# A change to a kernel

A Trainium2 kernel in raw Bass. Each change is traced through the code before it is run; then its result is given, and at the end why.

## The inputs

From the reference program:

~~~python
D_MODEL = 1024
BATCH = 1
SEQ = 512
DEPTH = 1
CHUNK = 64
EPS = 1e-6
SSD_WIDTH = D_MODEL // 2
SSD_HEAD_DIM = 64
SSD_HEADS = SSD_WIDTH // SSD_HEAD_DIM
SSD_GROUPS = 2
SSD_HEADS_PER_GROUP = SSD_HEADS // SSD_GROUPS
SSD_STATE = 128
CONV_WIDTH = 4
SSD_CONV_CH = SSD_WIDTH + 2 * SSD_GROUPS * SSD_STATE
DIFF_WIDTH = D_MODEL - SSD_WIDTH
DIFF_HEADS = 4
DIFF_VDIM = DIFF_WIDTH // DIFF_HEADS
DIFF_QKDIM = DIFF_VDIM // 2
ROPE_DIM = DIFF_QKDIM // 4
ROPE_THETA = 500000.0
Q_BLOCK = 128
QK_COLS = DIFF_HEADS * 2 * DIFF_QKDIM
SPLITS = (SSD_WIDTH,
          SSD_WIDTH + SSD_CONV_CH,
          SSD_WIDTH + SSD_CONV_CH + SSD_HEADS,
          SSD_WIDTH + SSD_CONV_CH + SSD_HEADS + QK_COLS,
          SSD_WIDTH + SSD_CONV_CH + SSD_HEADS + 2 * QK_COLS)
IN_COLS = SPLITS[-1] + DIFF_WIDTH
MIX_WIDTH = SSD_WIDTH + DIFF_WIDTH
PEER_HEADS = 8
N_KEYS = 128
N_EXPERTS = N_KEYS * N_KEYS
PEER_KEY_DIM = 256
PEER_HALF = PEER_KEY_DIM // 2
PEER_TOPK = 16
def setup_inputs(seed: int = 0) -> dict:
    key = jax.random.key(seed)
    ks = jax.random.split(key, 24)
    f32 = jnp.float32
    nrm = lambda k, shape, sc: jax.random.normal(k, shape, f32) * sc
    L = DEPTH
    dt0 = jnp.exp(jax.random.uniform(ks[5], (L, SSD_HEADS), f32) * (math.log(0.1) - math.log(0.001)) + math.log(0.001))
    return {
        'x': nrm(ks[0], (BATCH, SEQ, D_MODEL), 1.0),
        'mix_norm_w': 1.0 + nrm(ks[1], (L, D_MODEL), 0.05),
        'w_in': nrm(ks[2], (L, D_MODEL, IN_COLS), D_MODEL ** -0.5),
        'conv_w': nrm(ks[3], (L, CONV_WIDTH, SSD_CONV_CH), CONV_WIDTH ** -0.5),
        'conv_b': nrm(ks[4], (L, SSD_CONV_CH), 0.02),
        'dt_bias': dt0 + jnp.log(-jnp.expm1(-dt0)),
        'a_log': jnp.log(jax.random.uniform(ks[6], (L, SSD_HEADS), f32, 1.0, 16.0)),
        'd_skip': 1.0 + nrm(ks[7], (L, SSD_HEADS), 0.1),
        'ssd_norm_w': 1.0 + nrm(ks[8], (L, SSD_WIDTH), 0.05),
        'q_norm_w': 1.0 + nrm(ks[9], (L, DIFF_QKDIM), 0.05),
        'k_norm_w': 1.0 + nrm(ks[10], (L, DIFF_QKDIM), 0.05),
        'lambda_q1': nrm(ks[11], (L, DIFF_QKDIM), 0.1),
        'lambda_k1': nrm(ks[12], (L, DIFF_QKDIM), 0.1),
        'lambda_q2': nrm(ks[13], (L, DIFF_QKDIM), 0.1),
        'lambda_k2': nrm(ks[14], (L, DIFF_QKDIM), 0.1),
        'subln_w': 1.0 + nrm(ks[15], (L, DIFF_VDIM), 0.05),
        'w_out': nrm(ks[16], (L, MIX_WIDTH, D_MODEL), MIX_WIDTH ** -0.5),
        'ffn_norm_w': 1.0 + nrm(ks[17], (L, D_MODEL), 0.05),
        'peer_w_q': nrm(ks[18], (L, D_MODEL, PEER_HEADS * PEER_KEY_DIM), D_MODEL ** -0.5),
        'peer_sub_keys': nrm(ks[19], (L, PEER_HEADS, 2, N_KEYS, PEER_HALF), PEER_HALF ** -0.5),
        'peer_u': nrm(ks[20], (L, N_EXPERTS, D_MODEL), D_MODEL ** -0.5),
        'peer_v': nrm(ks[21], (L, N_EXPERTS, D_MODEL), 0.5),
    }
def setup_inputs(seed=0):
    import zlib
    import numpy as np
    out = dict(_drawn_inputs(seed))
    spreads = {}
    factors = {}
    for name, (base, spread) in spreads.items():
        noise = np.random.default_rng([zlib.crc32(name.encode()), seed]).standard_normal(out[name].shape)
        drawn = base * np.exp(spread * noise) if base else spread * noise
        out[name] = __import__('jax').numpy.asarray(drawn.astype(out[name].dtype))
    for name, factor in factors.items():
        out[name] = (out[name] * factor).astype(out[name].dtype)
    return out
~~~

## The kernel

This version passes the check below. Parts that the changes do not touch are left out, as marked.

~~~python
import math
import numpy as np
import concourse.bass as bass
from concourse import mybir
from contextlib import ExitStack
F32 = mybir.dt.float32
I32 = mybir.dt.int32
U32 = mybir.dt.uint32
ALU = mybir.AluOpType
ACT = mybir.ActivationFunctionType
AXX = mybir.AxisListType.X
P = 128
SEQ, DM = 512, 1024
NB = SEQ // P
KC = DM // P
HALF = 512
SSDW, HD, NH, NG, NST = 512, 64, 8, 2, 128
HPG = NH // NG
CONVW, CONVC = 4, 1024
CB = CONVC // P
DH, QKD, VD = 4, 64, 128
RD = 8
EPS = 1e-6
LAMBDA_INIT = 0.8 - 0.6 * math.exp(-0.3 * 0)
PH, TOPK, NKEY, NEXP = 8, 16, 128, 128 * 128
NSLOT = PH * TOPK
NEG = -3.0e38
NHALFW = 4
RING = 5
LAG = 44
MORE = 8
HB = NB // 2
HT = HB * P
UNIT = 2 * TOPK
NUNIT = HB * NSLOT // UNIT
NTOK = 4
NGRP = HT // NTOK
FIRSTJ = 64
LATE = 5
ACT_FROM = 0, 0
COL_Z, COL_XBC, COL_DT, COL_Q, COL_K, COL_V = 0, 512, 1536, 1544, 2056, 2568
IN_TILES = (COL_XBC, COL_XBC + 512, COL_Z, COL_Q, COL_K, COL_V)
R_DTB, R_ALOG, R_D, R_QN, R_KN, R_L = 0, 8, 16, 24, 88, 152
NROW = R_L + 4 * 64
C_ID, C_IOTA, C_TRI, C_COS, C_SIN = 0, 128, 256, 384, 384 + NB * RD
NCONST = C_SIN + NB * RD
V_MIX, V_SSD, V_SUB, V_CW, V_CB = 0, 8, 12, 13, 13 + CB * CONVW
V_FIRST = V_CB + CB
V_FFN = V_FIRST + TOPK
NCOLP = V_FFN + KC
COVER = (0, 2, 16), (2, 4, 8), (4, 8, 4), (8, 16, 2)
NCAND = sum((end - first) * n for first, end, n in COVER)
FIRST_OF = [sum((min(a, end) - first) * n for first, end, n in COVER if first < a) for a in range(TOPK)]
def bc(ap, axis, n):
    a = ap.unsqueeze(axis)
    shape = list(a.shape)
    shape[axis] = n
    return a.broadcast_to(shape)
# ... lines 59 to 76 left out
def work_order():
    on = lambda names, b: [(n, b) for n in names.split()]
    many = lambda name, first, end: [(name, i) for i in range(first, end)]
    stream = row_stream()
    place = [0]
    def rows(m):
        out = []
        while place[0] < len(stream) and (m or stream[place[0]][0] not in ("ru", "rv")):
            item = stream[place[0]]
            m -= item[0] in ("ru", "rv")
            out.append(item)
            place[0] += 1
        return out
    place_of_row = lambda: sum(kind in ("ru", "rv") for kind, _ in stream[:place[0]])
# ... lines 91 to 94 left out
    o += on("k2", 0) + on("v", 1) + many("qt", 0, 4)
    def attention(first, end, after, between):
        out = on("A", first) + on("A", first + 1) + between[:1] + on("c", first) + between[1:]
        for i in range(first, end):
# ... lines 99 to 115 left out
    def second_attention(first, end, after, between):
        out = on("m A", first) + on("m A", first + 1) + on("E", first) + between[:1] + on("c", first) + between[1:]
        for i in range(first, end):
            out += on("B", i)
            if first < i + 1 < end - 1:
                out += on("E", i + 1)
            if i + 1 < end:
                out += on("c", i + 1)
            if i + 2 < end:
                out += on("m A", i + 2)
            then = after.get(i, [])
            if i == 13:
                out += then[:1] + on("E", 15) + on("N", 2) + then[1:2] + on("n2", 2) + on("C", i) + then[2:]
            elif i > 13:
                out += then[:1] + on("C", i)
                out += on("nq", i // DH) if i == 15 else []
                out += then[1:]
            else:
                out += on("C", i)
                out += on("nq", i // DH) if i == 11 else []
                out += then
        return out
    after = {i: many("x", 9 + i, min(10 + i, 16)) for i in range(8)}
# ... lines 139 to 143 left out
    def pick(n):
        b, q = n // 4, n % 4
        return many("r", b * PH + 2 * q, b * PH + 2 * q + 2) + on("y yc", n)
# ... lines 147 to 149 left out
    o += on("v", 2) + on("q2", 1) + on("v", 3) + rows(2) + on("S2", 3) + many("qt", 6, 8) + on("S3", 3) + rows(1)
    at_start = many("W", 8, 9) + rows(2)
    first, second, keys, columns = pick(1)
    between = {9: [first], 10: [second], 11: [keys], 12: [columns] + rows(1)}
    after = {}
    for i in range(8, 16):
        after[i] = many("W", i + 1, min(i + 2, 16)) + (between[i] if i in between else rows({8: 3, 13: 1, 14: 3, 15: 0}[i]))
    after[15] = on("T", 2)
    after[15] += rows(2) + on("N n2", 3) + rows(2) + on("R0", 2) + on("T", 3) + rows(4) + on("R0", 3) + rows(5) + on("R1 Q", 2)
    after[15] += rows(4) + on("F", 2) + rows(1) + on("R1 Q", 3) + many("K", 4, 6) + on("F", 3) + on("U", 2) + many("K", 6, 8) + on("U", 3) + many("kc", 6, 8) + rows(7)
    o += second_attention(8, 16, after, at_start)
    o += many("W", 16, 20) + many("K", 8, 10) + pick(2) + rows(7) + many("W", 20, 24) + many("K", 10, 12)
    o += rows(12) + many("W", 24, 28) + many("K", 12, 14) + pick(3) + rows(9) + many("W", 28, 32) + on("gl", 0) + many("K", 14, 16)
    cost = {"r": 4.9, "y": 4.6, "yc": 4.0, "ru": 1.22, "rv": 1.25, "e": 0.0, "hg": 0.0, "H": 0.2, "w": 0.6, "ws": 1.0, "sel": 0.0, "oh": 1.0}
    work = []
    for n in (9, 11, 13, 15):
# ... lines 166 to 196 left out
    o += on("gm", NGRP - 1) + on("gw", NKEY - 1)
    first, second, keys, columns = pick(LATE)
    o += rows(2) + [first] + rows(2) + [second] + rows(1) + [keys] + rows(1) + [columns]
    for n in range(LATE + 1, NUNIT):
        first, second, keys, columns = pick(n)
        o += rows(14) + [first] + rows(14) + [second] + rows(12) + [keys] + rows(6) + [columns] + rows(18)
    o += rows(NSLOT * 2 * HB) + many("fin", 0, 2)
    return o
def block_program(nc, x, x_t, w_in, w_dt, w_out, w_q, keys_t, u, u_t, v, rows, ffn_w, cols, consts, out, away, x_kept):
    ctx = ExitStack()
    with ctx:
        def sb(name, shape, dt=F32):
            return ctx.enter_context(nc.sbuf_tensor(name, shape, dt))
        def sem(name):
            return ctx.enter_context(nc.semaphore(name))
        X = sb("X", [P, NB, DM])
        Y = sb("Y", [P, NB, DM])
        T8 = sb("T8", [P, 2, KC, HT])
        BIG = sb("BIG", [P, NKEY * HT])
        place = [0]
        first_of = {}
        def part(n, name=None):
            if name:
                first_of[name] = place[0]
            place[0] += n
            return BIG[:, place[0] - n:place[0]]
        W = part(NHALFW * 4 * HALF).rearrange("p (a n) -> p a n", a=NHALFW)
        XBC = part(CB * (HT + CONVW - 1), "XBC").rearrange("p (c n) -> p c n", c=CB)
        ROWS = part(NROW)
        ONES = part(P)
        TRIC = part(NCONST - 2 * P)
        Q2F = part(2 * PH * HT)
        Q2 = Q2F.rearrange("p (a n) -> p a n", n=HT)
        XC = Q2F[:, 0:CB * HT].rearrange("p (c n) -> p c n", c=CB)
        Z = Q2F[:, CB * HT:CB * HT + 2 * HALF].rearrange("p (b n) -> p b n", b=2)
        Q = Q2F[:, CB * HT + 2 * HALF:].rearrange("p (b n) -> p b n", b=2)
        K = part(2 * HALF, "K").rearrange("p (b n) -> p b n", b=2)
        QT = part(DH * HT, "QT").rearrange("p (h n) -> p h n", h=DH)
        DABF = part(DM)
        DAB = DABF.rearrange("p (h n) -> p h n", n=P)
        FW = DABF
        SEGF = part(DM, "SEG")
        SEG = SEGF.rearrange("p (g n) -> p g n", g=NG)
        AT = SEGF[:, 0:SEQ]
        DTT = SEGF[0:NH, 0:SEQ]
        PPF = part(4 * HALF, "PP")
        PP = PPF.rearrange("p (a j n) -> p a j n", a=2, j=2)
        XS, XDT, XDTE = PPF[:, 0:SSDW], PPF[:, SSDW:2 * SSDW], PPF[:, 2 * SSDW:3 * SSDW]
        BM = PPF[:, 3 * SSDW:3 * SSDW + NG * NST]
        CBM = PPF[:, 3 * SSDW + NG * NST:].rearrange("p (g n) -> p g n", g=NG)
        ST = part(SSDW, "ST")
        TMP = part(2 * HALF).rearrange("p (a n) -> p a n", a=2)
        FREEJ = -(-place[0] // HT)
        place[0] = FREEJ * HT
        SCA0 = part(4 * HALF).rearrange("p (a n) -> p a n", a=4)
        V = part(NB * HALF, "V").rearrange("p (b n) -> p b n", b=NB)
        KT = part(DH * SEQ).rearrange("p (h n) -> p h n", h=DH)
        SCA1 = part(4 * HALF).rearrange("p (a n) -> p a n", a=4)
        SC = [SCA0, SCA1, V, KT]
        SCR = BIG[:, place[0]:]
        SCRJ = place[0] // HT
        HBUF = BIG[:, :].rearrange("p (j t) -> p j t", t=HT)
        ISELS = SCR[:, 1152:1664].rearrange("p (b j k) -> p b j k", b=HB, j=2)
        CONST = sb("CONST", [P, 2 * P])
        COLS = sb("COLS", [P, NCOLP])
        IDENT = CONST[:, C_ID:C_ID + P]
        IOTA = CONST[:, C_IOTA:C_IOTA + NKEY]
        TRI = TRIC[:, 0:P]
        COS, SIN = TRIC[:, P:P + NB * RD], TRIC[:, P + NB * RD:P + 2 * NB * RD]
        SS = sb("SS", [P, 8 * NB])
        DT = sb("DT", [P, NB, NH])
        DTS = sb("DTS", [P, 6, NB * NH])
        DA = sb("DA", [P, NB, NH])
        ACS = sb("ACS", [P, NB, 2 * NH])
        EACS = sb("EACS", [P, NB, NH])
        DTE = sb("DTE", [P, NB, NH])
        CD = sb("CD", [P, NB, NH])
        AH = sb("AH", [P, NH])
        UV = sb("UV", [P, RING, DM])
        SMALL = sb("SMALL", [P, 64])
        TOPV = SMALL[:, 32:64].rearrange("p (j k) -> p j k", j=2)
        MX = sb("MX", [P, 2, 2])
        NMX = sb("NMX", [P, 2, 2])
        SUMS = sb("SUMS", [P, DH * NB, 2])
        RS = sb("RS", [P, 3, DH])
        NSQ = sb("NSQ", [P, NB, NG + DH])
        LAM = sb("LAM", [P, 6])
        LT = TMP[:, 0, 0:QKD]
        DIAG = TMP[:, 0, 0:2 * P].rearrange("p (b n) -> p b n", n=P)
        XW = Y[:, 0:2, :].rearrange("p b (c n) -> p (b c) n", n=HT)
        NORM0 = TMP[:, 1, 0:HT]
        SQT = Q2F[:, 0:KC * HT].rearrange("p (c n) -> p c n", n=HT)
        WC = sb("WC", [P, 8])
        G = sb("G", [P, NB, NSLOT])
        IDX = sb("IDX", [P, HB, NSLOT], I32)
        H = sb("H", [P, 2, UNIT])
        HG = sb("HG", [P, 2, UNIT])
        KT3 = sb("KT3", [P, 4, HT])
        SQ = KT3[:, :, :].rearrange("p (b a) n -> p b (a n)", b=2)
        SC_BACK = T8[:, 1].rearrange("p c n -> p (c n)").rearrange("p (a n) -> p a n", a=4)
# ... lines 297 to 299 left out
            def part(n):
                place[0] += n
                return m[:, place[0] - n:place[0]]
# ... lines 303 to 310 left out
        KEYS_A = Q2F[:, 0:PH * NKEY].rearrange("p (a n) -> p a n", n=NKEY)
        KEYS = Y[:, HB:NB, :].rearrange("p b (a n) -> p (b a) n", n=NKEY)
        ONEHOT = X[:, HB:NB, :].rearrange("p q (a i k) -> p q a i k", a=2, i=NTOK)
        STREAM = [T8[:, 0, 0:4, :].rearrange("p c n -> p (c n)"), T8[:, 0, 4:8, :].rearrange("p c n -> p (c n)"),
                  Y[:, HB, :], Y[:, HB + 1, :]]
        NS = len(STREAM)
        def u_place(j):
            return X[:, j, :] if j in (2, 3) else STREAM[j % NS]
        BANKS = ctx.enter_context(nc.psum_tensor("BANKS", [P, 8, HALF], F32))
        PS = [BANKS[:, i, :] for i in range(8)]
# ... lines 321 to 330 left out
        dt_step, dt_act, da_ready = sem("dt_step"), sem("dt_act"), sem("da_ready")
        dab_ready, ssd_in, ssd_in_free, seg_full, seg_ready, seg_exp = (sem(n) for n in (
            "dab_ready", "ssd_in", "ssd_in_free", "seg_full", "seg_ready", "seg_exp"))
        m_ready, xdt_ready, y_full, yoff_full, st_full, y_free, st_ready, y_sq = (sem(n) for n in (
            "m_ready", "xdt_ready", "y_full", "yoff_full", "st_full", "y_free", "st_ready", "y_sq"))
        qk_ready, qk_sq = sem("qk_ready"), sem("qk_sq")
        ut_full, ut_done = sem("ut_full"), sem("ut_done")
        sc_full, mx_ready, exp_done, at_ready, att_full, att_done, pv_full, o_sq = (sem(n) for n in (
            "sc_full", "mx_ready", "exp_done", "at_ready", "att_full", "att_done", "pv_full", "o_sq"))
        yrs_half, yrs_done = sem("yrs_half"), sem("yrs_done")
        res_full, res_free = sem("res_full"), sem("res_free")
        q2_full, q2_done, ks_full, ks_done = (sem(n) for n in ("q2_full", "q2_done", "ks_full", "ks_done"))
        chosen, g_raw, g_exp, idx_ready = (sem(n) for n in ("chosen", "g_raw", "g_exp", "idx_ready"))
# ... lines 344 to 355 left out
        ORDER = work_order()
        nth = lambda names: {s: i for i, s in enumerate(s for s in ORDER if s[0] in names)}
        JOB = {s: n for s, n in nth(("x", "dt", "acs", "z", "q", "k", "v", "qt")).items()}
        fills = [s for s in JOB if s[0] == "x" and s[1] >= CB]
        JOB = {s: n for n, s in enumerate(s for s in JOB if s not in fills)}
        NORMS, TURNS, ROOTS = nth(("N", "F")), nth(("T",)), nth(("q1", "k1", "N"))
        SQUARES, RES = nth(("qs", "ks")), nth(("R0", "R1"))
        ROWSEQ = nth(("ru", "rv"))
        KW, JS, done = {}, {}, [0, 0]
        for step, i in ORDER:
# ... lines 366 to 371 left out
        WEIGHED = {j: n for n, j in enumerate(j for j in range(NKEY) if KW[j])}
        COPIED = {g: n for n, g in enumerate(g for g in range(NGRP) if JS[g] < NKEY)}
        kind_of = lambda n: 2 if n >= NUNIT else int(n >= LATE)
        CHOSEN = nth(("r",))
        EXPS = nth(("e",))
        DENSE = {t: m for m, t in enumerate(t for t in ORDER if t[0] == "y" and t[1] >= NUNIT)}
        RAW = {n: m for m, n in enumerate(n for step, n in ORDER if step == "y" and ("e", n) in EXPS)}
        POS = {s: i for i, s in enumerate(ORDER)}
        rows_until = lambda step: sum(s[0] in ("ru", "rv") for s in ORDER[:POS[step]])
        FIRST_V = rows_until(("gm", NGRP - 1))
        def spaces():
            in_use = {"K": RING + 3, "ST": RING + 3, "QT": RING + 4, "SEG": RING + 5, "PP": RING + 5, "V": RING + 6}
            def opened(step, name, at, guard, end):
                first = RING + at // DM if name == "XBC" else rows_until(step) + in_use[name] + 1
                return first_of[name] + at, first, guard, end
# ... lines 387 to 397 left out
        SPACES = spaces()
        LAST_IN = {}
# ... lines 400 to 421 left out
        PLACES = ring_places()
        CLOSED = {}
# ... lines 424 to 428 left out
        def row_place(s):
            k, _, _, at, _ = PLACES[s]
            return UV[:, k, :] if k < RING else BIG[:, at:at + DM]
        def q_at(half, hj):
            return hj if half else PH + hj % PH
        def abs_count(g):
            return sum(NTOK - ACT_FROM[i % 2] for i in range(g))
        def y_count(kind, b):
            return 1 + NORMS[("NF"[kind - 1], b)]
        def turned(b):
            return (t_done, 2 * KC + TURNS[("T", b)] + 1), (t_late, TURNS[("T", b)] + 1)
        def t_count(b):
            return 2 * TURNS[("T", b)]
        v_bank = lambda b: 1 if b == NB - 1 else 2
        w_bank = lambda i: 0 if PH <= i < 2 * PH else i % 2 + 2 * (i in (16, 17))
        def T_BANK(kind, b):
            return {(1, 1): 4, (1, 3): 4, (2, 2): 6, (2, 3): 4}.get((kind, b), 0)
        drained = lambda name, b: JOB[(name, b)] + 1
        in_x, zqkv = [w_in[0], w_in[1]], [w_in[i] for i in range(2, 6)]
        wo = [w_out[0], w_out[1]]
        wq = [w_q[i] for i in range(4)]
# ... lines 450 to 457 left out
        WDT = K[:, 0, 0:KC * NH]
        block = ctx.enter_context(nc.Block())
        @block.sync
        def _(sp):
            def load(b):
                sp.dma_start(X[:, b, :], x[b * P:(b + 1) * P, :]).then_inc(ld_x[b], 16)
            def load_tile(n, mat):
                for half in range(2):
                    s = (2 * n + half) % NHALFW
                    sp.dma_start(W[:, s, :], mat[half]).then_inc(w_full[s], 16)
            sp.dma_start(COLS[:], cols).then_inc(ld_cols, 16)
            sp.dma_start(T8[:, 0, 0:2], x_t[:, 0, 0:2]).then_inc(ld_t_first, 16)
            sp.dma_start(W[:, 0, 0:2 * HALF], tiles[0][0][:, 0:2 * HALF]).then_inc(w_first, 16)
            sp.dma_start(T8[:, 0, 2:4], x_t[:, 0, 2:4]).then_inc(ld_t[0], 16)
            sp.dma_start(T8[:, 0, 4:8], x_t[:, 0, 4:8]).then_inc(ld_t_upper, 16)
            sp.dma_start(W[:, 0, 2 * HALF:], tiles[0][0][:, 2 * HALF:]).then_inc(w_full[0], 16)
            sp.dma_start(W[:, 1, :], tiles[0][1]).then_inc(w_full[1], 16)
            load(2)
            load(3)
            sp.dma_start(CONST[:], consts[:, 0:2 * P]).then_inc(ld_id, 16)
            sp.dma_start(T8[:, 1], x_t[:, 1]).then_inc(ld_t[1], 16)
            sp.dma_start(WDT, w_dt).then_inc(ld_par, 16)
            sp.dma_start(TRIC, consts[:, 2 * P:NCONST]).then_inc(ld_par, 16)
            sp.dma_start(ROWS, rows).then_inc(ld_par, 16)
            for n, mat in enumerate(tiles):
                if n == 0:
# ... lines 484 to 490 left out
                if n == 18:
                    sp.wait_ge(yoff_full, NB - 1)
                    sp.dma_start(KEYS_A, keys_t[:, PH:2 * PH, :]).then_inc(ld_keys, 16)
                if n == 8:
                    sp.wait_ge(y_free, 6)
                    sp.dma_start(FW, ffn_w).then_inc(ld_fw, 16)
                if n in (22, 23):
                    sp.wait_ge(ut_full, 2 * NB - 2 * (n == 22))
                    part = slice((n - 22) * PH, (n - 21) * PH)
                    sp.dma_start(KEYS[:, part, :], keys_t[:, part, :]).then_inc(ld_keys if n == 22 else ld_upper, 16)
                if n >= 2:
                    sp.wait_ge(*products_of[n - 2])
                load_tile(n, mat)
            sp.wait_ge(f_act, 2 * HB)
            sp.dma_start(x_kept, X[:, HB:NB, :].rearrange("p b n -> p (b n)")).then_inc(x_away, 16)
            for j in range(NKEY):
                if j in (2, 3):
# ... lines 508 to 517 left out
            for j in range(NKEY):
                if j < NS:
                    sp.wait_ge(hd_full, NKEY - (NKEY - 1 - j) % NS)
                else:
# ... lines 522 to 525 left out
                    if j == 2 * NS:
                        sp.wait_ge(gb_full, NGRP)
                        sp.wait_ge(x_away, 16)
                        sp.dma_start(X[:, HB:NB, :].rearrange("p b n -> p (b n)"), x_kept).then_inc(x_back, 16)
                    sp.wait_ge(vd_full, j - NS + 1)
                sp.dma_start(STREAM[j % NS], v_j[j]).then_inc(v_in[j % NS], 16)
            def store_block(b):
                sp.wait_ge(used, ROWSEQ[("rv", (b + 1) * NSLOT - 1)] + 1)
                sp.dma_start(out[b * P:(b + 1) * P, :], X[:, b, :]).then_inc(stored, 16)
            def store_half(b, n):
                sp.wait_ge(out_ready, 2 * (b - HB) + n + 1)
                part = slice(n * HALF, (n + 1) * HALF)
                sp.dma_start(out[b * P:(b + 1) * P, part], X[:, b, part]).then_inc(stored, 16)
# ... lines 539 to 541 left out
            store_half(2, 1)
            sp.wait_ge(stored, 16 * (HB + 2 * HB))
        @block.tensor
        def _(pe):
            tile = [0]
            read_by = [(y_free, 6), (y_free, 6)]
            def bank_01(c, signal, count):
                pe.wait_ge(*read_by[c])
                read_by[c] = (signal, count)
                return PS[c]
            def transpose_block(kind, b):
                for c in range(2):
                    if kind == 2 and b >= HB:
                        pe.wait_ge(f_act, 2 * (b - HB) + c + 1)
                    elif c == 0:
                        pe.wait_ge((n_half, f_half)[kind - 1], b + 1)
# ... lines 558 to 569 left out
                    for i in range(4):
                        last = nc.tensor.transpose(bank[:, i * P:(i + 1) * P],
                                                   Y[:, b, (4 * c + i) * P:(4 * c + i + 1) * P], IDENT)
                    last.then_inc(ut_full if kind == 2 else t_full, 1)
            def weights_in(halves=2):
                n = tile[0]
                tile[0] += 2
                for half in range(halves):
                    pe.wait_ge(w_full[(n + half) % NHALFW], 16 * ((n + half) // NHALFW + 1))
                return n
            job = [0]
            def next_bank():
                j = job[0]
                job[0] += 1
                if j >= 4:
                    pe.wait_ge(proj_free, j - 3)
                return PS[4 + j % 4]
            def scale_map(half):
                if half == 0:
                    pe.wait_ge(ones_set, 1)
                    pe.wait_ge(sq_v, 1)
                    for c in range(2):
                        last = nc.tensor.matmul(PS[0][:, 0:HT], ONES, SQT[:, c, :], start=(c == 0), stop=(c == 1))
                else:
                    for b in range(2):
                        pe.wait_ge(diag_ready, b + 1)
                        last = nc.tensor.matmul(PS[1][:, b * P:(b + 1) * P], ONES, DIAG[:, b, :], start=True, stop=True)
                last.then_inc(scale_full, 1)
# ... lines 598 to 613 left out
            def x_weights(n, cb, c):
                at = c * (HALF // 2) + cb % 2 * P
                return W[:, (n + cb % 4 // 2) % NHALFW, at:at + P]
            def channels(half, cb, n, bank, signal, halves=(), weights=None):
                src = T8[:, half]
                for c in range(KC):
                    if len(halves) == KC or halves and c % 4 == 0:
                        pe.wait_ge(*halves[c * len(halves) // KC])
                    if weights:
                        wt = weights(n, cb, c)
                    else:
                        wt = W[:, (n + c // 4) % NHALFW, (c % 4) * HALF + cb % 4 * P:(c % 4) * HALF + (cb % 4 + 1) * P]
                    last = nc.tensor.matmul(bank[:, 0:HT], wt, src[:, c, :], start=(c == 0), stop=(c == KC - 1))
                last.then_inc(signal, 1)
            def tokens(b, n, bank, signal, halves=()):
                for c in range(KC):
                    if halves and c % 4 == 0:
                        pe.wait_ge(*halves[c // 4])
                    wt = W[:, (n + c // 4) % NHALFW, (c % 4) * HALF:(c % 4 + 1) * HALF]
                    last = nc.tensor.matmul(bank[:, :], T8[:, b // 2, c, b % 2 * P:(b % 2 + 1) * P], wt,
                                            start=(c == 0), stop=(c == KC - 1))
                last.then_inc(signal, 1)
# ... lines 636 to 686 left out
            def scores(i):
                b, h = i // DH, i % DH
                if i % 8 == 0:
                    pe.wait_ge(proj_free, job[0])
                if i >= 2:
                    pe.wait_ge(exp_done, 2 * (i - 1))
                for j in range(2):
                    last = nc.tensor.matmul(PS[4 + 2 * (i % 2) + j][:, 0:P * (b + 1)],
                                            QT[j * QKD:(j + 1) * QKD, h, b % 2 * P:(b % 2 + 1) * P],
                                            KT[j * QKD:(j + 1) * QKD, h, 0:P * (b + 1)], start=True, stop=True)
                    last.then_inc(sc_full, 1)
            def transpose_map(i):
                pe.wait_ge(at_ready, i + 1)
                if i >= 1:
                    pe.wait_ge(att_done, i)
                for kb in range(i // DH + 1):
                    last = nc.tensor.transpose(PS[3][:, kb * P:(kb + 1) * P],
                                               PP[:, i % 2, 0, kb * P:(kb + 1) * P], IDENT)
                last.then_inc(att_full, 1)
# ... lines 706 to 719 left out
            for step, i in ORDER:
# ... lines 721 to 791 left out
                    tokens(i, wo_at[c0], bank_01(RES[(step, i)] % 2, res_free, RES[(step, i)] + 1), res_full,
                           turned(i))
                elif step == "W":
                    half, j = i // (2 * PH), i % (2 * PH)
                    if j % 4 == 0:
                        n = weights_in()
                    channels(half, j, n, PS[w_bank(i)] if w_bank(i) > 1 else bank_01(w_bank(i), q2_done, i + 1), q2_full,
                             [(ut_done, 4 * half + 3 + c) for c in range(2)])
                elif step == "K":
                    half, c, b = i // 8, i % 8 // 2, i % 2
                    if half:
                        pe.wait_ge(*((ld_keys, 48) if c < 2 else (ld_upper, 16)))
                    else:
                        pe.wait_ge(ld_keys, 16 if c < 2 else 32)
                    bank = bank_01(i % 2, ks_done, i + 1)
                    for k in range(4):
                        hj = 4 * c + k
                        pe.wait_ge(q2_done, 2 * PH * half + hj + 1)
                        last = nc.tensor.matmul(bank[:, k * P:(k + 1) * P], Q2[:, q_at(half, hj), b * P:(b + 1) * P],
                                                KEYS[:, hj, :] if half or c < 2 else KEYS_A[:, hj - PH, :],
                                                start=True, stop=True)
                    last.then_inc(ks_full, 1)
                elif step == "gl":
                    if i == 0:
                        pe.wait_ge(y_ready, y_count(1, NB - 1))
                        pe.wait_ge(att_done, 16)
                    if i == 2:
                        pe.wait_ge(ks_done, 16)
                    pe.wait_ge(u_in[i % NS], 16 * (i // NS + 1))
                    if i >= 4:
                        pe.wait_ge(ge_done, i - 3)
                        if KW[i - 4]:
                            pe.wait_ge(gw_done, WEIGHED[i - 4] + 1)
# ... lines 825 to 848 left out
            def v_half(j, t, n):
                return nc.tensor.matmul(PS[4 + 2 * t + n][:, :], HBUF[:, j, t * P:(t + 1) * P],
                                        STREAM[j % NS][:, n * HALF:(n + 1) * HALF], start=(j == 0),
                                        stop=(j == NKEY - 1), skip_group_check=True)
            def v_products(j, t):
                for n in range(2):
                    last = v_half(j, t, n)
                return last
# ... lines 857 to 880 left out
        def _(act):
# ... lines 882 to 900 left out
            def drain_bank(dst, func=ACT.Copy, view=None, scale=1.0):
                j = job[0]
                job[0] += 1
                act.wait_ge(proj_full, j + 1)
                src = PS[4 + j % 4][:, :] if view is None else view(PS[4 + j % 4])
                nc.scalar.activation(dst, src, func, scale=scale).then_inc(proj_free, 1)
            for step, i in ORDER:
# ... lines 908 to 918 left out
                elif step == "cv":
                    act.wait_ge(conv_done, i + 1)
                    nc.scalar.activation(XC[:, i % CB, :], XC[:, i % CB, :], ACT.Silu,
                                         bias=COLS[:, V_CB + i % CB:V_CB + i % CB + 1]).then_inc(xc_done, 1)
                elif step == "dt" and i == 0:
                    drain_bank(DTT, view=lambda t: t[0:NH, :])
# ... lines 925 to 1032 left out
                elif step == "Q":
                    act.wait_ge(res_free, RES[("R1", i)] + 1)
                    act.wait_ge(t_full, t_count(i) + 2)
                    nc.scalar.activation(Y[:, i, :], X[:, i, :], ACT.Square,
                                         accum_out=SS[:, i:i + 1]).then_inc(sq_done, 1)
                elif step == "U":
                    for c in range(2):
                        act.wait_ge(ut_full, 2 * i + c + 1)
                        if i < HB:
                            last = nc.scalar.activation(T8[:, 0, 4 * c:4 * c + 4, i % 2 * P:(i % 2 + 1) * P],
                                                        PS[c][:, :].rearrange("p (i n) -> p i n", n=P), ACT.Copy)
                        else:
                            for k in range(4):
                                w = V_FFN + 4 * c + k
                                last = nc.scalar.activation(T8[:, 1, 4 * c + k, i % 2 * P:(i % 2 + 1) * P],
                                                            PS[T_BANK(2, i) + c][:, k * P:(k + 1) * P], ACT.Copy,
                                                            scale=COLS[:, w:w + 1])
                        last.then_inc(ut_done, 1)
                elif step == "F":
                    act.wait_ge(rs_half, 3 + i)
# ... lines 1053 to 1059 left out
                elif step == "W":
                    if i % 8 == 0:
                        act.wait_ge(y_free, 12 if i else 6)
                    if i == 16:
                        act.wait_ge(ks_full, 8)
                    act.wait_ge(q2_full, i + 1)
                    nc.scalar.activation(Q2[:, q_at(i // (2 * PH), i % (2 * PH)), :], PS[w_bank(i)][:, 0:HT], ACT.Copy).then_inc(q2_done, 1)
                elif step == "kc" or step == "K" and i not in (6, 7):
                    act.wait_ge(ks_full, i + 1)
# ... lines 1069 to 1088 left out
                elif step == "gm" and JS[i] < NKEY:
                    if i == 0:
                        act.wait_ge(chosen, 2 * PH + 2 * LATE)
                        act.wait_ge(sc_away, 16)
                        act.wait_ge(idx_ready, LATE)
                        act.wait_ge(selt_done, 2 * HB)
                        act.wait_ge(used, CLOSED[FIRSTJ] + 1)
                    act.wait_ge(gm_done, i + 1)
# ... lines 1097 to 1128 left out
        def _(dve):
            seq = [0]
            def link(ins):
                seq[0] += 1
                ins.then_inc(dve_seq, 1)
                dve.wait_ge(dve_seq, seq[0])
            tt, ts, stt = nc.vector.tensor_tensor, nc.vector.tensor_scalar, nc.vector.scalar_tensor_tensor
            def inverse_mean(dst, src, n):
                link(ts(dst, src, 1.0 / n, EPS, ALU.mult, ALU.add))
                return nc.vector.reciprocal(dst, dst)
            def evacuate_transposes(b):
                dve.wait_ge(t_full, t_count(b) + 1)
                src = PS[2 if b == 2 else T_BANK(1, b)][:, :].rearrange("p (i n) -> p i n", n=P)
                tt(T8[:, b // 2, 0:4, b % 2 * P:(b % 2 + 1) * P], src, bc(WC[:, 0:4], 2, P), ALU.mult).then_inc(t_done, 1)
            nc.vector.memset(ONES, 1.0).then_inc(ones_set, 1)
            link(nc.vector.memset(XBC[:, :, 0:CONVW - 1], 0.0))
# ... lines 1145 to 1196 left out
            dve.wait_ge(dt_act, 3)
            stt(DA[:, :, :], DT[:, :, :], -1.0, bc(AH[:, :], 1, NB), ALU.mult, ALU.mult).then_inc(da_ready, 1)
            for i in range(2):
                a = ROWS[:, R_L + 128 * i:R_L + 128 * i + QKD]
# ... lines 1201 to 1222 left out
            def head_squares(name, half):
                for b in range(2):
                    dve.wait_ge(qk_sq, 2 * SQUARES[(name + "s", half)] + b + 1)
                    last = nc.vector.reduce_sum(SS[:, 8 * b:8 * b + 8],
                                                SQ[:, b, :].rearrange("p (g d) -> p g d", d=QKD), AXX)
                link(last)
                inverse_mean(SS[:, 0:16], SS[:, 0:16], QKD).then_inc(yrs_half, 1)
# ... lines 1230 to 1247 left out
            def ssd_steps(b):
                if b:
                    dve.wait_ge(seg_full, NG * b)
                nc.vector.tensor_copy(DAB[:, :, :], bc(DA[:, b, :], 2, P)).then_inc(dab_ready, 1)
            def ssd_first(b):
                if b:
                    dve.wait_ge(st_full, b)
                dve.wait_ge(ssd_in_free, 3 * b + 2)
                tt(CBM[:, :, :], PS[1][:, NG * P:2 * NG * P].rearrange("p (g n) -> p g n", n=P),
                   bc(TRI, 1, NG), ALU.mult).then_inc(ssd_in_free, 1)
                dve.wait_ge(ssd_in_free, 3 * b + 3)
                tt(hd3(XDT), hd3(XS), bc(DT[:, b, :], 2, HD), ALU.mult).then_inc(xdt_ready, 1)
                dve.wait_ge(xdt_ready, 2 * b + 1)
                if b < NB - 1:
                    dve.wait_ge(dt_act, 6)
                    tt(hd3(XDTE), hd3(XDT), bc(DTE[:, b, :], 2, HD), ALU.mult).then_inc(xdt_ready, 1)
            def ssd_weighted(b):
                for g in range(NG):
                    dve.wait_ge(seg_exp, NG * b + g + 1)
                    m = SEG[:, g, :].rearrange("p (h n) -> p h n", n=P)
                    tt(m, m, bc(CBM[:, g, :], 1, HPG), ALU.mult).then_inc(m_ready, 1)
            def ssd_second(b):
                y = Y[:, b, 0:SSDW]
# ... lines 1271 to 1281 left out
            def ssd_third(b):
                if b < NB - 1:
                    dve.wait_ge(st_full, b + 1)
                    if b == 0:
                        nc.vector.tensor_copy(ST, PS[1][:, :]).then_inc(st_ready, 1)
                    else:
                        link(tt(hd3(ST), hd3(ST), bc(CD[:, b, :], 2, HD), ALU.mult))
                        tt(ST, ST, PS[1][:, :], ALU.add).then_inc(st_ready, 1)
                    dve.wait_ge(st_ready, b + 1)
                y = Y[:, b, 0:SSDW]
                dve.wait_ge(proj_free, drained("z", b))
                tt(y, y, Z[:, b % 2, :], ALU.mult).then_inc(y_free, 1)
            def top16(rows):
                for vals, values, places in rows:
                    last = nc.vector.max(values[:, 0:8], vals)
# ... lines 1297 to 1308 left out
            def choose(b, h):
                n = b * (PH // 2) + h // 2
                _, CAND, _, TOPS, POS, TOPI, _, _ = pick_space(kind_of(n))
# ... lines 1312 to 1315 left out
                top16([(sc[:, 2 * h + j, :], TOPV[:, j, :], TOPI[:, h % POS.shape[1], j, :]) for j in range(2)])\
                    .then_inc(chosen, 1)
                dve.wait_ge(chosen, CHOSEN[("r", b * PH + h)] + 1)
                for first, end, n in COVER:
                    cand = CAND[:, FIRST_OF[first]:FIRST_OF[first] + (end - first) * n]
# ... lines 1321 to 1325 left out
            def choice_space(n):
                b, q = n // 4, n % 4
                OH, _, ISELU, TOPS, POS, TOPI, PAB, STEP = pick_space(kind_of(n))
                nh = POS.shape[1]
                to = slice((q + 1) * UNIT - nh * TOPK, (q + 1) * UNIT)
                isel = ISELU if b < HB else ISELS[:, b - HB, :, to]
                oh = OH.rearrange("p (k c) -> p k c", c=TOPK)
                o4 = OH.rearrange("p (h k c) -> p h k c", h=nh, c=TOPK)
                return b, q, nh, to, isel, oh, o4, TOPS, POS, TOPI, PAB, STEP
# ... lines 1335 to 1353 left out
            def columns_of_choice(n):
                b, q, nh, to, isel, oh, o4, TOPS, POS, TOPI, PAB, STEP = choice_space(n)
                link(tt(oh, bc(IOTA[:, 0:TOPK], 1, nh * TOPK), bc(PAB[:, 4, :], 2, TOPK), ALU.is_equal))
                link(tt(o4, o4, bc(TOPI[:, :, 1, :], 2, TOPK), ALU.mult))
                last = nc.vector.reduce_sum(isel[:, 1, :], oh, AXX)
                if b >= HB:
                    last.then_inc(dense_keys, 1)
                    dve.wait_ge(dense_keys, DENSE[("y", n)] + 1)
                else:
                    link(last)
                    stt(IDX[:, b, q * UNIT:(q + 1) * UNIT], isel[:, 0, :], float(NKEY), isel[:, 1, :],
                        ALU.mult, ALU.add).then_inc(idx_ready, 1)
            def softmax_of(g, n, at):
                g3 = g.rearrange("p (h k) -> p h k", k=TOPK)
                link(nc.vector.reduce_sum(SMALL[:, at:at + n], g3, AXX))
                link(nc.vector.reciprocal(SMALL[:, at:at + n], SMALL[:, at:at + n]))
                return tt(g3, g3, bc(SMALL[:, at:at + n], 2, TOPK), ALU.mult)
# ... lines 1371 to 1383 left out
            for step, i in ORDER:
# ... lines 1385 to 1442 left out
                    tt(Y[:, i, SSDW:DM].rearrange("p (h d) -> p h d", d=VD),
                       PS[v_bank(i)][:, :].rearrange("p (h d) -> p h d", d=VD), bc(RS[:, 1, :], 2, VD),
                       ALU.mult).then_inc(y_ready, 1)
                    dve.wait_ge(y_ready, y_count(1, i))
                elif step == "T":
                    evacuate_transposes(i)
                elif step in ("R0", "R1"):
                    c0 = int(step[1])
                    dve.wait_ge(res_full, RES[(step, i)] + 1)
                    if i < HB:
                        dve.wait_ge(ld_x[i], 16)
                    xb = X[:, i, c0 * HALF:(c0 + 1) * HALF]
                    tt(xb, xb, PS[RES[(step, i)] % 2][:, :], ALU.add).then_inc(res_free, 1)
# ... lines 1456 to 1472 left out
                elif step == "ws":
                    dve.wait_ge(g_exp, EXPS[("e", 4 * i + 3)] + 1)
                    softmax_of(G[:, i, :], PH, 8).then_inc(sel_ready, 1)
                    dve.wait_ge(sel_ready, i - HB + 1)
                elif step in ("ru", "rv"):
                    s, n = ROWSEQ[(step, i)], i // UNIT
# ... lines 1479 to 1516 left out
        def _(pool):
            ROWS_IN_ORDER = list(ROWSEQ)
            def fetch(s):
                kind, i = ROWS_IN_ORDER[s]
                if kind == "ru" and i % UNIT == 0:
                    pool.wait_ge(idx_ready, i // UNIT + 1)
                b, c = i // NSLOT, i % NSLOT
                k, fill, last_user, _, guard = PLACES[s]
                if last_user is not None:
                    pool.wait_ge(used, last_user + 1)
                if guard:
                    pool.wait_ge(*guard)
                pool.indirect_dma_start(row_place(s), None, u if kind == "ru" else v,
                                        bass.IndirectOffsetOnAxis(IDX[:, b, c:c + 1], 0)).then_inc(row_in[k], 16)
            for s in range(len(ROWSEQ)):
                fetch(s)
def kernel(**inputs):
# ... lines 1534 to 1537 left out
    rows = np.concatenate([vec(n) for n in ("dt_bias", "a_log", "d_skip", "q_norm_w", "k_norm_w",
                                            "lambda_q1", "lambda_k1", "lambda_q2", "lambda_k2")])
# ... lines 1540 to 1567 left out
    args = [nc.dram_tensor(k, a.shape, F32, kind="ExternalInput").ap() for k, a in arrays.items()]
    args.append(nc.dram_tensor("out", (SEQ, DM), F32, kind="ExternalOutput").ap())
    args += [nc.dram_tensor(k, (P, n * HALF), F32, kind="Internal").ap() for k, n in (("away", 3), ("x_kept", 4))]
# ... lines 1571 to 1574 left out
~~~

## The check

Each version is built for the chip and then run in the instruction-level simulator with its race detector on. The run must end, and the outputs must be finite and agree with the reference within bounds. A version can fail by a data race, a semaphore race, a deadlock, NaN or inf, wrong values, a read of memory that it has not written, or a refusal by the build. The simulator fills memory that was never written with NaN and refuses most reads of bytes that still belong to an earlier tile.

## Change 1, to the kernel above

~~~diff
--- before.py
+++ after.py
@@ -125,8 +125,10 @@
                 out += on("m A", i + 2)
             then = after.get(i, [])
             if i == 13:
-                out += then[:1] + on("E", 15) + on("N", 2) + then[1:2] + on("n2", 2) + on("C", i) + then[2:]
-            elif i > 13:
+                out += then[:1] + on("E", 15) + on("C", i)
+            elif i == 14:
+                out += on("N", 2) + then[:2] + on("n2", 2) + on("C", i) + then[2:]
+            elif i == 15:
                 out += then[:1] + on("C", i)
                 out += on("nq", i // DH) if i == 15 else []
                 out += then[1:]
@@ -153,10 +155,10 @@
     between = {9: [first], 10: [second], 11: [keys], 12: [columns] + rows(1)}
     after = {}
     for i in range(8, 16):
-        after[i] = many("W", i + 1, min(i + 2, 16)) + (between[i] if i in between else rows({8: 3, 13: 1, 14: 3, 15: 0}[i]))
+        after[i] = many("W", i + 1, min(i + 2, 16)) + (between[i] if i in between else rows({8: 3, 13: 0, 14: 3, 15: 0}[i]))
     after[15] = on("T", 2)
-    after[15] += rows(2) + on("N n2", 3) + rows(2) + on("R0", 2) + on("T", 3) + rows(4) + on("R0", 3) + rows(5) + on("R1 Q", 2)
-    after[15] += rows(4) + on("F", 2) + rows(1) + on("R1 Q", 3) + many("K", 4, 6) + on("F", 3) + on("U", 2) + many("K", 6, 8) + on("U", 3) + many("kc", 6, 8) + rows(7)
+    after[15] += rows(3) + on("N n2", 3) + rows(2) + on("R0", 2) + on("T", 3) + rows(4) + on("R0", 3) + rows(5) + on("R1 Q", 2)
+    after[15] += rows(4) + on("F", 2) + rows(1) + on("R1 Q", 3) + many("K", 4, 6) + on("F", 3) + on("U", 2) + many("K", 6, 8) + on("U", 3) + many("kc", 6, 8) + rows(2) + on("ul", 3) + rows(5)
     o += second_attention(8, 16, after, at_start)
     o += many("W", 16, 20) + many("K", 8, 10) + pick(2) + rows(7) + many("W", 20, 24) + many("K", 10, 12)
     o += rows(12) + many("W", 24, 28) + many("K", 12, 14) + pick(3) + rows(9) + many("W", 28, 32) + on("gl", 0) + many("K", 14, 16)
@@ -200,7 +202,7 @@
     for n in range(LATE + 1, NUNIT):
         first, second, keys, columns = pick(n)
         o += rows(14) + [first] + rows(14) + [second] + rows(12) + [keys] + rows(6) + [columns] + rows(18)
-    o += rows(NSLOT * 2 * HB) + many("fin", 0, 2)
+    o += rows(2 * HB * NSLOT - place_of_row() - 1) + on("fin", 0) + rows(1) + on("fin", 1)
     return o
 def block_program(nc, x, x_t, w_in, w_dt, w_out, w_q, keys_t, u, u_t, v, rows, ffn_w, cols, consts, out, away, x_kept):
     ctx = ExitStack()
@@ -334,7 +336,7 @@
         m_ready, xdt_ready, y_full, yoff_full, st_full, y_free, st_ready, y_sq = (sem(n) for n in (
             "m_ready", "xdt_ready", "y_full", "yoff_full", "st_full", "y_free", "st_ready", "y_sq"))
         qk_ready, qk_sq = sem("qk_ready"), sem("qk_sq")
-        ut_full, ut_done = sem("ut_full"), sem("ut_done")
+        ut_full, ut_done, ut_lower = sem("ut_full"), sem("ut_done"), sem("ut_lower")
         sc_full, mx_ready, exp_done, at_ready, att_full, att_done, pv_full, o_sq = (sem(n) for n in (
             "sc_full", "mx_ready", "exp_done", "at_ready", "att_full", "att_done", "pv_full", "o_sq"))
         yrs_half, yrs_done = sem("yrs_half"), sem("yrs_done")
@@ -440,7 +442,7 @@
         def t_count(b):
             return 2 * TURNS[("T", b)]
         v_bank = lambda b: 1 if b == NB - 1 else 2
-        w_bank = lambda i: 0 if PH <= i < 2 * PH else i % 2 + 2 * (i in (16, 17))
+        w_bank = lambda i: 0 if PH <= i < 2 * PH else i % 2 + 2 * (i >= 2 * PH)
         def T_BANK(kind, b):
             return {(1, 1): 4, (1, 3): 4, (2, 2): 6, (2, 3): 4}.get((kind, b), 0)
         drained = lambda name, b: JOB[(name, b)] + 1
@@ -795,8 +797,12 @@
                     half, j = i // (2 * PH), i % (2 * PH)
                     if j % 4 == 0:
                         n = weights_in()
-                    channels(half, j, n, PS[w_bank(i)] if w_bank(i) > 1 else bank_01(w_bank(i), q2_done, i + 1), q2_full,
-                             [(ut_done, 4 * half + 3 + c) for c in range(2)])
+                    if i == 2 * PH:
+                        pe.wait_ge(ut_done, 6)
+                    if j >= 2 and half:
+                        pe.wait_ge(q2_done, i - 1)
+                    channels(half, j, n, PS[w_bank(i)] if half else bank_01(w_bank(i), q2_done, i + 1), q2_full,
+                             [(ut_lower, 1), (ut_done, 7)] if half else [(ut_done, 3), (ut_done, 4)])
                 elif step == "K":
                     half, c, b = i // 8, i % 8 // 2, i % 2
                     if half:
@@ -815,6 +821,7 @@
                     if i == 0:
                         pe.wait_ge(y_ready, y_count(1, NB - 1))
                         pe.wait_ge(att_done, 16)
+                        pe.wait_ge(q2_done, 4 * PH - 1)
                     if i == 2:
                         pe.wait_ge(ks_done, 16)
                     pe.wait_ge(u_in[i % NS], 16 * (i // NS + 1))
@@ -1037,11 +1044,14 @@
                                          accum_out=SS[:, i:i + 1]).then_inc(sq_done, 1)
                 elif step == "U":
                     for c in range(2):
-                        act.wait_ge(ut_full, 2 * i + c + 1)
+                        if (i, c) != (NB - 1, 0):
+                            act.wait_ge(ut_full, 2 * i + c + 1)
                         if i < HB:
                             last = nc.scalar.activation(T8[:, 0, 4 * c:4 * c + 4, i % 2 * P:(i % 2 + 1) * P],
                                                         PS[c][:, :].rearrange("p (i n) -> p i n", n=P), ACT.Copy)
                         else:
+                            if (i, c) == (NB - 1, 0):
+                                continue
                             for k in range(4):
                                 w = V_FFN + 4 * c + k
                                 last = nc.scalar.activation(T8[:, 1, 4 * c + k, i % 2 * P:(i % 2 + 1) * P],
@@ -1446,6 +1456,10 @@
                     dve.wait_ge(y_ready, y_count(1, i))
                 elif step == "T":
                     evacuate_transposes(i)
+                elif step == "ul":
+                    dve.wait_ge(ut_full, 2 * i + 1)
+                    tt(T8[:, 1, 0:4, P:2 * P], PS[T_BANK(2, i)][:, :].rearrange("p (i n) -> p i n", n=P),
+                       bc(COLS[:, V_FFN:V_FFN + 4], 2, P), ALU.mult).then_inc(ut_lower, 1)
                 elif step in ("R0", "R1"):
                     c0 = int(step[1])
                     dve.wait_ge(res_full, RES[(step, i)] + 1)
~~~

### Trace

1. Hunks in order.
 - `second_attention`: for i=13 `N 2`, `n2 2` and `then[1:]` leave; for i=14 `N 2`, W15, one row and `n2 2` precede `C 14`.
 - `after`: rows at 13 go from 1 to 0, the rows after `T 2` from 2 to 3; `ul 3` enters after `kc 6, 7` and two rows.
 - Tail: `fin 0` moves ahead of the last row.
 - New semaphore `ut_lower`.
 - `w_bank`: W16..31 all go to banks 2 and 3.
 - PE `W`: new waits on `ut_done`, `q2_done`, `ut_lower`; no `bank_01` for half 1.
 - PE `gl 0`: wait `q2_done` 31.
 - ACT `U`: part (3, 0) is skipped.
 - DVE `ul`: PS[4] times COLS into T8[:,1,0:4,128:256].

2. Attention order. Old: B13, c14, m/A15, W14, E15, N2, row, n2 2, C13, B14, c15, W15, C14. New: B13, c14, m/A15, W14, E15, C13, B14, c15, N2, W15, row, n2 2, C14. Does anything overwrite the block 2 product before `n2 2` reads it? `v_bank` gives bank 2 for block 2 and bank 1 for block 3, `transpose_map` writes PS[3], scores use 4..7, and W14 is in bank 0. None is bank 2. `nq 2` is queued at i=11, before N2 in both orders. The RS contents between them pass c12..c14 in the old order too, and c15 is the only new one; its body is left out. Among members of the `nth` sets ("N","F"), ("T",), ("q1","k1","N"), no order changes, so those counts stay.

3. Are rows lost at i=13? `then` is W14 plus `rows(0)`. With m=0 the loop in `rows` emits only non-row items standing at the cursor. Every earlier `rows(m)` call already continued through such items before stopping at a row, so `rows(0)` is empty, and dropping `then[1:]` drops nothing. At 14, `then` is W15 and three rows; `then[:2]` and `then[2:]` together cover it. The row taken away at 13 comes back in `rows(3)`. ROWSEQ, `rows_until` and the used counts are computed from ORDER, so they follow. The `spaces` details are left out.

4. Tail. Total rows are 2*2*128 = 512. Could the argument be negative, which would consume everything? After `pick(7)` only 18 rows are requested, while unit 7 has 32 `ru` and 32 `rv`, all later than its indices, so at least 46 remain. The argument is at least 45. `rows` stops at the 512th row, then `fin 0`, then the last row and `fin 1`. Could `fin 0` block the last row in a cycle? It needs the dense products, which need STREAM loads. SP issues all those loads in its j loop before any store helper is called, and only the stores wait on the last `used`. No cycle shows. The `fin` body is left out.

5. ACT `U`. U0, U1, U2 give `ut_done` 2, 4, 6. For i=3, c=0 the wait is skipped and `continue` belongs to the c loop, so neither activation nor increment happens. c=1 waits `ut_full` 8 and raises `ut_done` to 7. PE asks for 3 and 4 in half 0: block 1, c=0 and c=1, as before. In half 1 W16 asks for 6, then `ut_lower` 1 at c=0 and `ut_done` 7 at c=4. `len(halves)` is 2, so the index c*2//8 gives 0 then 1. Block 2's columns are covered by 6, block 3's lower chunks by `ut_lower`, the upper ones by 7. The printed lines ask for no eighth increment.

6. DVE `ul`. `ut_full` 7 is the c=0 transpose group of block 3 in PS[T_BANK(2,3)] = PS[4]. The input is [128,4,128] in PSUM, the other input is COLS from SBUF broadcast to the same shape, the output is fp32 SBUF: one PSUM input only, which the Trainium skill's PSUM page allows. The factors V_FFN+0..3 equal the scale used by ACT for c=0.
 Do earlier readers of T8[:,1] still run? PE read it in R0 and R1 of block 3, queued before these transposes; the TensorE page says matmuls complete in program order, so `ut_full` 7 covers them. ACT writes chunks 4..7 and block 2's columns, disjoint bytes. ACT reads PS[5], another bank. COLS on DVE: the wait for `ld_cols` lies in left-out lines, but DVE must derive WC from column parameters well before, so a wait is probable.
 DVE reaches `ul` after two rows; PE's U3 stands earlier in ORDER and needs nothing from `ul`.

7. Banks 2 and 3 for W16..31. W16 and W17 used them before too. Bank 2's last holder is block 2's first transposes, read by DVE; PE waits on `turned(2)` before R0. Bank 3's last map is read before the values of 15. W18: waits `q2_done` 17, so W16 is drained. W24: waits 23, W22 drained. W31: waits 30, W29 drained. Each matches the bank reused. ACT W16 still waits `ks_full` 8, so KEYS_A and the older Q2 data are finished.

8. Banks 0 and 1. `read_by` no longer has W entries after the first half. K8 waits on K6's `ks_done` 7, K9 on 8, K14 on 13: right, as ACT drains K in index order with `kc 6, 7` before K8.

9. `gl 0` against W. Does it overwrite an undrained bank? The last even tile W30 is drained at `q2_done` 31. The bank choice of `gl` is left out, but `i == 2` waiting `ks_done` 16 and `i >= 4` waiting `ge_done` i-3 fit a ring 2, 3, 0, 1. Bank 3 for `gl 1` needs W31 drained, 32. K14 and K15 precede it in the printed part of ORDER and wait up to 16+15+1 = 32. PS[4] and PS[5] are next written after W16's waits, so ul's read is ordered.

10. Deadlock. W16 needs U2 and U3 on ACT and `ul` on DVE, all earlier in ORDER. `gl 0` needs ACT's W30, also earlier. KEYS loads use `ut_full` 6 and 8, unchanged on PE.

11. Weighing. No fault is found in the printed lines. The riskiest new access is DVE's write to T8[:,1] from PS[4], closed on entry by `dve.wait_ge(ut_full, 2 * i + 1)` and on exit by `(ut_lower, 1)` at W16. The remaining risk is a left-out wait on `ut_done` 8 or a different `gl` bank. The forecast is a pass.

Verdict before the run: it passes the check (chance of passing: 80 in 100).

### Result

The version passed the check.

## Why change 1 passed

A near version failed with a data race:

~~~text
PsumBankConflict: PSUM bank conflict (core 0): Activation READ(BANKS) and the earlier PE WRITE(BANKS) both use PSUM bank 2, partitions 0-31, and nothing orders them: the earlier instruction is PE instruction #982 and engine Activation is only synchronized with PE instructions through #972.
Prior Instruction I-2130 :  PE Matmult out=[dt.float32@BANKS_set+1024:[[4096, 128], [1, 256]]] in=[dt.float32@T8_set+2304:[[4096, 128], [1, 256]], dt.float32@T8_set+128:[[4096, 128], [1, 128]]] start_tensor_calc=False stop_tensor_calc=False tile_size=(128, 128) tile_position=(0, 0) 
[cut]
~~~

From that version to this one:

~~~diff
--- before.py
+++ after.py
@@ -822,4 +822,5 @@
                         pe.wait_ge(y_ready, y_count(1, NB - 1))
                         pe.wait_ge(att_done, 16)
+                        pe.wait_ge(q2_done, 4 * PH - 1)
                     if i == 2:
                         pe.wait_ge(ks_done, 16)
~~~

The easiest place to break is the handover of PSUM bank 2 from the last query products to `gl 0`. The new `w_bank`, with `2 * (i >= 2 * PH)`, puts W30 in bank 2 and W31 in bank 3; before it they used banks 0 and 1, so a late W drain could not meet `gl 0` in bank 2. ORDER puts `gl 0` directly after W31 and ahead of K14, so no K wait helps. The wait inside W31 reaches only 30, the drain of W29.

`pe.wait_ge(q2_done, 4 * PH - 1)` waits for 31, which ACT's drain of W30 supplies. The near version lacks only this line. Its message shows PE writing `BANKS_set+1024`, which is bank 2, from T8+2304 (half 1, chunk 1) and T8+128 (`STREAM[0]`): likely `gl 0`'s second product. The Activation read is likely W30's drain, ordered with PE only through #972, while the write is #982.

The deciding rule, from the message and the PSUM page of the Trainium skill, is that two engines using one bank and quadrant must be ordered. That page adds a collision error and wrong data on a chip; this was not run there. W31's bank 3 is covered before `gl 1` by K14's wait for 32.

The trace in hindsight. The forecast was right. Step 9 decided it: W30 in bank 2, drained at `q2_done` 31, with 32 needed for bank 3; both recount correctly. Step 2 is false in two places. "B13, c14" leaves out `E 14`, which the code inserts at i=13 in both orders. The old order passes only c13 and c14 between `nq 2` and `N 2`, not c12..c14, because c12 is queued at i=11 before `C 11` and `nq 2`. Nothing turns on either. Step 9's ring was a guess from waits; the message confirms bank 2 for `gl 0` only. Step 6 guessed at the `ld_cols` wait, and step 2 left c15's body open. Step 11's doubt over a left-out wait for `ut_done` 8 is settled for the simulator by the run ending. Step 11 ranked the T8 write first, though the near fault lies at the bank handover.

To carry over. When a change moves a series of products to other PSUM banks, find the next writer of each new bank in issue order and check that it waits for the count of that bank's last drain. A wait inside the series with a lag of two leaves the last two drains uncovered.
